# A change to a kernel

A Trainium2 kernel in Tile. Each change is traced through the code before it is run; then its result is given, and at the end why.

## The inputs

From the reference program:

~~~python
D_MODEL = 1024
BATCH = 1
SEQ = 256
DEPTH = 1
LRU_WIDTH = 1024
LRU_HEADS = 16
LRU_HEAD_DIM = LRU_WIDTH // LRU_HEADS
LRU_CONV = 4
LRU_C = 8.0
HYENA_WIDTH = 1024
HYENA_ORDER = 2
HYENA_CONV = 3
FILTER_EMB = 33
FILTER_BANDS = (FILTER_EMB - 1) // 2
FILTER_HIDDEN = 64
DECAY_FAST = 0.3
DECAY_SLOW = 1.5
DECAY_TARGET = 1e-2
N_BRANCHES = 2
IN_COLS = 2 * LRU_WIDTH + (HYENA_ORDER + 1) * HYENA_WIDTH + N_BRANCHES * D_MODEL
N_EXPERTS = 16
CAPACITY_FACTOR = 2
D_FF_EXPERT = 2 * D_MODEL
EPS = 1e-6
DEPTH_2 = 2
CHUNK = 64
N_MEM = 256
HEAD_DIM = 64
A_HEADS = 6
A_WIDTH = A_HEADS * HEAD_DIM
A_DECAY_LORA = 32
A_ICLR_LORA = 32
A_VRES_LORA = 32
A_GATE_LORA = 64
A_GN_EPS = 64e-5
A_PROJ = 3 * A_WIDTH + A_DECAY_LORA + A_ICLR_LORA + A_GATE_LORA
B_HEADS = 6
B_WIDTH = B_HEADS * HEAD_DIM
B_PREV_CHUNKS = 8
B_BAND = (B_PREV_CHUNKS + 1) * CHUNK
REL_MAX = 256
N_REL = CHUNK - 1 + REL_MAX + 1
C_GROUPS = 4
C_GROUP_DIM = 64
C_WIDTH = C_GROUPS * C_GROUP_DIM
X_HEADS = 4
def setup_inputs(seed=0):
    out = dict(first_inputs(seed))
    for name, value in second_inputs(seed + 1).items():
        if name != "x":
            out[name + "_2"] = value
    return out
def setup_inputs(seed=0):
    import zlib
    import numpy as np
    out = dict(_drawn_inputs(seed))
    spreads = {}
    factors = {'g_mix': 3.905,
     'lru_b_r': 8.0,
     'lru_b_i': 8.0,
     'conv_b_b': 8.0,
     'filt_b1': 5.806,
     'filt_b2': 2.816,
     'filt_freq': 8.0,
     'g_ffn': 3.399,
     'g_final': 4.459,
     'a_k_k_2': 8.0,
     'a_gn_b_2': 6.207,
     'b_q_gain_2': 5.756,
     'b_k_gain_2': 5.164,
     'norm_cross_2': 4.269,
     'norm_mem_2': 2.908,
     'x_q_gain_2': 4.378,
     'x_k_gain_2': 4.433}
    for name, (base, spread) in spreads.items():
        noise = np.random.default_rng([zlib.crc32(name.encode()), seed]).standard_normal(out[name].shape)
        drawn = base * np.exp(spread * noise) if base else spread * noise
        out[name] = __import__('jax').numpy.asarray(drawn.astype(out[name].dtype))
    for name, factor in factors.items():
        out[name] = (out[name] * factor).astype(out[name].dtype)
    return out
~~~

## The kernel

This version passes the check below. Parts that the changes do not touch are left out, as marked.

~~~python
import itertools
import math
from contextlib import ExitStack, contextmanager
import numpy as np
import concourse.bass as bass
import concourse.tile as tile
from concourse import mybir
from concourse.masks import make_identity
F32 = mybir.dt.float32
F32R = mybir.dt.float32r
BF16 = mybir.dt.bfloat16
AF = mybir.ActivationFunctionType
OP = mybir.AluOpType
PSUM = bass.MemoryType.PSUM
AX = mybir.AxisListType.X
P = 128
T = 256
D = 1024
KT = 8
# ... lines 20 to 36 left out
def filter_constants():
# ... lines 38 to 42 left out
    lo, hi = math.log(1e-2) / 1.5, math.log(1e-2) / 0.3
# ... lines 44 to 59 left out
CONST2 = [("mask", 128), ("rst", 256), ("inv", 512), ("lev", 160), ("i32", 32), ("bones", 128), ("bones2", 2),
# ... lines 61 to 97 left out
def pack(inputs):
    I = {k: np.asarray(v) for k, v in inputs.items()}
    A = {}
# ... lines 101 to 108 left out
    vec = {
        "g_mix": col(I["g_mix"][0]), "caw": col(I["conv_a_w"][0]), "cab": col(I["conv_a_b"][0]),
        "cbw": col(I["conv_b_w"][0]), "cbb": col(I["conv_b_b"][0]), "br": col(I["lru_b_r"][0]),
        "bi": col(I["lru_b_i"][0]), "lam": col(I["lru_lambda"][0]), "fbias": col(I["filt_bias"][0]),
        "fb1": pad128(I["filt_b1"][0][:, None]), "fb2": np.tile(I["filt_b2"][0][:, None], (2, 1)),
        "ff0": pad128(I["filt_freq"][0, 0][:, None]), "ff1": np.tile(I["filt_freq"][0, 1][:, None], (2, 1)),
# ... lines 115 to 129 left out
    S = lambda n: I[n + "_2"]
# ... lines 131 to 161 left out
    bias = np.full((2, 128, 6, 384), -1e30, np.float32)
# ... lines 163 to 170 left out
    two = lambda v: np.concatenate([v, v])[:, None]
    for l in range(2):
        vec = {n: col(S(n)[l]) for n in ("norm_ffn1", "norm_mix", "norm_cross", "norm_mem", "norm_ffn2")}
        vec.update(mu=col(S("a_mu")[l][np.r_[1152:1280, 384:1152, 0:384]]), w0=col(S("a_w0")[l]), a0=col(S("a_a0")[l]), k_k=col(S("a_k_k")[l]),
                   k_a=col(S("a_k_a")[l]), r_k=col(S("a_r_k")[l].reshape(384)), gn_g=col(S("a_gn_g")[l]),
                   gn_b=col(S("a_gn_b")[l]), v0=col(S("a_v0")[l - 1]) if l else np.zeros((128, 3), np.float32),
                   qg=two(S("b_q_gain")[l]), kg=two(S("b_k_gain")[l]), pscale=col(S("c_pool_scale")[l]),
                   xqg=col(S("x_q_gain")[l]), xkg=col(S("x_k_gain")[l]))
# ... lines 179 to 191 left out
class Net:
    def __init__(s, ctx, tc, A):
        s.tc, s.nc, s.A, s.late = tc, tc.nc, A, ctx
        nc = s.nc
        pool = lambda n, b, **k: ctx.enter_context(tc.tile_pool(name=n, bufs=b, **k))
        s.const = pool("const", 1)
# ... lines 198 to 212 left out
    def bank(s, shape, name="acc"):
        return s.acc.tile(shape, F32, name=name, tag="acc")
    def trb(s, shape, name="trb"):
        return s.tr.tile(shape, F32, name=name, tag="tr")
    def load_vec(s, key, spec, pool=None):
        off, n = offsets(spec)
        t = (pool or s.const).tile([P, n], F32, name=key)
        s.nc.scalar.dma_start(t, s.A[key])
        return lambda name, i=0: t[:, off[name][0] + i:off[name][0] + i + 1], \
            lambda name, a=0, b=None: t[:, off[name][0] + a:off[name][0] + (off[name][1] if b is None else b)]
# ... lines 223 to 245 left out
        s.nc.vector.tensor_tensor(l, src, h.bitcast(F32), op=OP.subtract)
    def rstd(s, src, eps, n=2):
# ... lines 248 to 257 left out
    def rstd_halves(s, src, eps=1e-6):
# ... lines 259 to 314 left out
        ps = s.bank([P, 2, T])
# ... lines 316 to 358 left out
    def first(s):
        with s.tc.tile_pool(name="phmix", bufs=1) as s.sl:
# ... lines 361 to 363 left out
    def mixer(s):
        nc, A, vec = s.nc, s.A, s.nc.vector
        V, VS = s.V1 = s.load_vec("vec1", VEC1, s.sl)
# ... lines 367 to 383 left out
        def siren(lhsT, rhs, n, b, f, o, eng):
# ... lines 385 to 393 left out
            c2 = float(np.float32(np.round((2 * math.pi - c1) * 2.0 ** 22) / 2.0 ** 22))
# ... lines 395 to 410 left out
        for b in range(2):
            cs = slice(512 * b, 512 * b + 512)
# ... lines 413 to 435 left out
        def halves(q, xh, xl, out):
            pe, po = s.bank([P, 512]), s.bank([P, 512])
            for i, (part, x) in enumerate(((dr[0], xh), (dr[1], xh), (dr[0], xl))):
# ... lines 439 to 444 left out
            vec.tensor_tensor(out(1), one, t, op=OP.subtract)
        def spectrum(n, K, *sds):
# ... lines 447 to 450 left out
            def taps(q, b):
                cs = slice(512 * b, 512 * b + 512)
                sd = s.slot(sds[b], "sd", [P, 2, 2, 512], F32R)
                for rr in range(2):
                    ps = s.bank([P, 512])
                    s.mm3(ps, [v[:, rr, :] for v in hr[q]], (w3h[:, cs], w3l[:, cs]), True, True)
                    t = s.tmp([P, 512])
                    vec.tensor_tensor(t, ps, decay[:, rr, cs], op=OP.mult)
                    s.split2(t, sd[:, 0, rr, :], sd[:, 1, rr, :])
                return lambda: halves(q, sd[:, 0], sd[:, 1], lambda f: K[q][:, f, cs])
# ... lines 461 to 470 left out
        def conv(dst, taps, wname, ch0, b):
            nt = 24 if wname == "cbw" else 8
            def evac(ps):
                for c in range(2):
                    y, ch = dst[:, c, :], ch0 + c
                    for sh, i in taps:
                        if sh == 0:
                            nc.scalar.activation(y, ps[:, c, :], AF.Identity, bias=V(b, ch),
                                                 scale=V(wname, nt * i + ch))
                    for sh, i in taps:
                        w = V(wname, nt * i + ch)
# ... lines 482 to 493 left out
        def table(dst, src, fn):
            with after(lasts):
                i = nc.scalar.activation(dst, src, fn)
            return i
        def lru(d, xa, hA, slots, th=None):
            R, G = [s.slot(q, "lru", [P, KT, T]) for q in slots[:2]]
            lw = s.wload(A["lru_w"][d]).rearrange("p (g t c) -> p g t c", g=2, t=8)
            for j in range(4):
                for g, dst, bn in ((0, R, "br"), (1, G, "bi")):
                    ps = s.bank([P, 2, T])
                    for c in range(2):
                        nc.tensor.matmul(ps[:, c, :], lw[:, g, 2 * j + c, :], xa[:, 2 * j + c, :], start=True, stop=True)
                    for c in range(2):
                        k = 2 * j + c
                        lasts.append(nc.scalar.activation(dst[:, k, :], ps[:, c, :], AF.Sigmoid, bias=V(bn, 8 * d + k)))
# ... lines 509 to 511 left out
            for k in range(8):
                lasts.append(nc.scalar.activation(th[:, k, :], R[:, k, :], AF.Tanh, scale=sp[:, 8 * d + k:8 * d + k + 1]))
# ... lines 514 to 516 left out
            for k in range(8):
                with after(lasts):
                    exps.append(nc.scalar.activation(R[:, k, :], R[:, k, :], AF.Exp,
# ... lines 520 to 525 left out
            for j, M in enumerate(Ms):
                vec.scalar_tensor_tensor(M, pair(R, j), 1.0, pair(th, j), op0=OP.add, op1=OP.mult)
# ... lines 528 to 530 left out
            for j, M in enumerate(Ms):
                vec.tensor_scalar(M, M, -1.0, 1.0, op0=OP.mult, op1=OP.add)
                vec.scalar_tensor_tensor(pair(th, j), pair(R, j), 1.0, pair(th, j), op0=OP.add, op1=OP.mult)
                nc.gpsimd.memset(pair(th, j)[:, :, st:st + 1], 1.0)
                vec.tensor_tensor(pair(G, j), pair(G, j), pair(th, j), op=OP.mult)
                for k in (2 * j, 2 * j + 1):
                    if d == 0:
                        vec.tensor_tensor_scan(hA[:, k, :], M[:, k % 2, :], G[:, k, :], 0.0, op0=OP.mult, op1=OP.add)
                    else:
                        vec.tensor_tensor_scan(th[:, k, ::-1], M[:, k % 2, ::-1], G[:, k, ::-1], 0.0,
# ... lines 541 to 544 left out
        def forward(z, K, us, sds):
            def turn(b):
                sd = s.slot(sds[b], "sd", [P, 2, 2, 512], F32R)
                for rr in range(2):
# ... lines 549 to 552 left out
                    vec.tensor_tensor(sd[:, 1, rr, :], ps, sd[:, 0, rr, :].bitcast(F32), op=OP.subtract)
# ... lines 554 to 556 left out
            for b in range(2):
                cs = slice(512 * b, 512 * b + 512)
                U = s.slot(us, "U", [P, 4, 512])
# ... lines 560 to 566 left out
                for f in range(2):
                    ur, ui, kr, ki = U[:, f, :], U[:, 2 + f, :], K[0][:, f, cs], K[1][:, f, cs]
# ... lines 569 to 573 left out
                    vec.tensor_tensor(ur, ur, ki, op=OP.subtract)
# ... lines 575 to 578 left out
                vec.tensor_tensor(K[0][:, 0, cs], r0, r1, op=OP.add)
                nc.gpsimd.tensor_tensor(K[1][:, 0, cs], i0, i1, op=OP.subtract)
                vec.tensor_tensor(K[0][:, 1, cs], r0, r1, op=OP.subtract)
                nc.gpsimd.tensor_tensor(K[1][:, 1, cs], i0, i1, op=OP.add)
                yield
        def backward(n, j, z, K, xg):
            ps = s.bank([P, 2, 2, P])
            for c in range(2):
                ks = slice((2 * j + c) * P, (2 * j + c + 1) * P)
# ... lines 588 to 591 left out
            for c in range(2):
                k = 2 * j + c
                zv = z[:, k, :].rearrange("p (m r) -> p r m", r=2)
                vec.scalar_tensor_tensor(zv, zv, V("fbias", 8 * n + k), ps[:, c], op0=OP.mult, op1=OP.add)
                vec.tensor_tensor(z[:, k, :], z[:, k, :], xg[:, c, :], op=OP.mult)
        def proj(aps, xT, evac):
            for j, ap in enumerate(aps):
                assert s.feed_key() == ap
                yield from s.lin_T_steps(None, xT, evac(j))
        K = [s.slot(f"K{q}", f"K{q}", [P, 2, D]) for q in range(2)]
        z = s.slot("z", "z", [P, KT, T])
        with after(first):
            lam = VS("lam")
            e, q1, q2, pl, sp, sp2 = [s.sm.tile([P, 16], F32, name=f"sv{i}", bufs=1) for i in range(6)]
# ... lines 606 to 677 left out
        K = [s.slot(f"K{q}", f"K{q}", [P, 2, D]) for q in range(2)]
# ... lines 679 to 701 left out
        def w_o(b):
            def evac(t, ps):
                xv = s.x[:, t, 512 * b:512 * b + 512]
                vec.tensor_tensor(xv, xv, ps, op=OP.add)
# ... lines 706 to 714 left out
    def router_start(s):
# ... lines 716 to 721 left out
        s.logits = s.bank([16, T])
        warm = s.sm.tile([1, 1], F32, name="warm", bufs=1)
# ... lines 724 to 736 left out
    def moe(s):
        nc, A = s.nc, s.A
# ... lines 739 to 741 left out
        V, VS = s.V1
        def wload(ap):
# ... lines 744 to 750 left out
            ts = [s.spl.tile([P, 1024], F32, name="wc", tag=n) for n in ("wh", "wl")]
            for c in range(2):
                nc.sync.dma_start(ts[c], ap[:, 1024 * c:1024 * c + 1024])
            return lambda j: ts[j // 2][:, 512 * (j % 2):512 * (j % 2) + 512]
# ... lines 755 to 760 left out
        xs = s.slot("X", "xs", [P, 2, D])
# ... lines 762 to 766 left out
        mx = s.sm.tile([P, 2], F32, name="mx", bufs=1)
        nc.vector.tensor_reduce(mx, pl, axis=AX, op=OP.max, negate=True)
        nc.vector.tensor_tensor(mx, mx, r, op=OP.mult)
        aff = s.slot("hsd01", "aff", [P, 2, E], tag="hsd01")
        sm = s.sm.tile([P, 2], F32, name="smx", bufs=1)
        for t in range(2):
            nc.scalar.activation(aff[:, t, :], pl[:, t, :], AF.Exp, scale=r[:, t:t + 1], bias=mx[:, t:t + 1],
# ... lines 774 to 780 left out
        at = s.slot("hsd10", "affT", [E, T], tag="hsd10")
        nc.scalar.copy(at, pa)
        wk = s.tmp([E, T])
        m8 = s.sm.tile([E, 8], F32, name="m8", bufs=1)
# ... lines 785 to 790 left out
        cnt = s.sm.tile([E, 1], F32, name="cnt", bufs=1)
        nc.vector.tensor_scalar(gt, at, thr, 0.0, op0=OP.is_gt, op1=OP.add, accum_out=cnt)
        nc.vector.tensor_scalar(eq, at, thr, None, op0=OP.is_equal)
# ... lines 794 to 810 left out
        def gather(g, halves=(0, 1)):
            for kk in halves:
                ps = s.bank([P, 4, 4 * C])
# ... lines 814 to 824 left out
        for e in range(E):
            es = slice(e % 4 * C, (e % 4 + 1) * C)
            pg, pu = s.bank([P, 512]), s.bank([P, 512])
# ... lines 828 to 852 left out
            py = [s.bank([P, 512]), s.bank([P, 512])]
            for b in range(2):
                for t in range(4):
                    c = wload(A["w_down"][e, t, b])
                    for j in range(4):
                        nc.tensor.matmul(py[b][32 * j:32 * j + 32, :], ht[:, t, 32 * j:32 * j + 32], c(j),
                                         start=t == 0, stop=t == 3)
            for b in range(2):
                cs = slice(512 * b, 512 * b + 512)
                ye = s.tmp([P, 512])
                nc.scalar.copy(ye, py[b])
                for t in range(2):
                    ps = s.bank([P, 512])
                    nc.tensor.matmul(ps, sc[:, t * P:(t + 1) * P], ye, start=True, stop=True)
                    nc.vector.tensor_tensor(s.x[:, t, cs], s.x[:, t, cs], ps, op=OP.add)
    def ffn(s, l, which, first=False):
        nc, A = s.nc, s.A
        with s.tc.tile_pool(name=f"ph{which}{l}", bufs=1) as ph:
            V = s.V2[l][0]
            wi, wo, wt = A[f"ffn{which}_wi"][l], A[f"ffn{which}_wo"][l], A[f"ffn{which}_wt"][l]
            hT = (ph.tile([P, KT, T], F32R, name="hTh"), ph.tile([P, KT, T], F32R, name="hTl"))
# ... lines 874 to 885 stand in the diff
                r = s.rstd_halves(s.x)
                nc.vector.tensor_tensor(r, r, r1, op=OP.mult)
            hid = (ph.tile([P, 22, T], F32R, name="hidh"), ph.tile([P, 22, T], F32R, name="hidl"))
            def finish(f0, n, hs):
                for a in range(0, n, 2):
                    ps = s.trb([P, 2, T])
                    for j in range(2):
                        for t in range(2):
                            nc.tensor.transpose(ps[:, j, t * P:(t + 1) * P],
                                                hs[t][:, (a + j) * P:(a + j + 1) * P], s.ident)
                    f = f0 + a
                    nc.scalar.copy(hid[0][:, f:f + 2, :], ps)
                    nc.vector.tensor_tensor(hid[1][:, f:f + 2, :], ps, hid[0][:, f:f + 2, :].bitcast(F32),
                                            op=OP.subtract)
            for i in range(5):
                g = {}
                hs = {}
# ... lines 903 to 905 left out
                def ev_up(t, ps):
                    hs[t] = g[t]
# ... lines 908 to 910 left out
                finish(4 * i, 4, hs)
            hs = {}
            def ev_last(t, ps):
                hs[t] = s.tmp([P, 256])
                nc.scalar.activation(hs[t], ps[:, 0:256], AF.Silu, scale=r[:, t:t + 1])
                nc.vector.scalar_tensor_tensor(hs[t], ps[:, 256:512], r[:, t:t + 1], hs[t], op0=OP.mult,
                                               op1=OP.mult)
            s.lin_A([wi[20], wi[21]], hT, 8, ev_last)
            finish(20, 2, hs)
            for b in range(2):
                cs = slice(512 * b, 512 * b + 512)
                s.lin_A([wo[5 * b + i] for i in range(5)] + [wt[b]], hid, 22,
                        lambda t, ps: nc.vector.scalar_tensor_tensor(
                            s.x[:, t, cs], ps, 0.5, s.x[:, t, cs], op0=OP.mult, op1=OP.add))
    def mix(s, l):
        with s.tc.tile_pool(name=f"phm{l}", bufs=1) as s.ph:
# ... lines 927 to 935 left out
    def mix_(s, l):
        nc, A, ph, vec, C2 = s.nc, s.A, s.ph, s.nc.vector, s.C2
        V, VS = s.V2[l]
        w_in, qk = A["w_in_2"][l], A["qkv2"][l]
        flat = lambda t: t.rearrange("p a b -> p (a b)")
        ch = lambda t: t.rearrange("p q (c t) -> p q c t", t=64)
# ... lines 942 to 945 left out
        s.to_T(s.x, lambda k: V("norm_mix", k), *hT)
# ... lines 947 to 954 left out
        om = s.sm.tile([P, 10], F32, name="om", bufs=1)
        vec.tensor_scalar(om, VS("mu"), -1.0, 1.0, op0=OP.mult, op1=OP.add)
        X, Kk, Vv, R = pa[:, 0], pa[:, 1:4], pa[:, 4:7], pa[:, 7:10]
        def feat(j):
            def evac(ps):
                raw = s.tmp([P, 2, T])
                vec.tensor_tensor(raw, ps, rsb2, op=OP.mult)
                for c in range(2):
                    i = 2 * j + c
                    y = pa[:, i, :]
                    nc.scalar.activation(y, raw[:, c, :], AF.Copy, scale=om[:, i:i + 1])
                    vec.scalar_tensor_tensor(y[:, 1:], raw[:, c, :T - 1], V("mu", i), y[:, 1:],
                                             op0=OP.mult, op1=OP.add)
# ... lines 968 to 980 stand in the diff
        nc.scalar.activation(X[64:128, :], X[64:128, :], AF.Sigmoid)
        nc.scalar.activation(X[0:32, :], X[0:32, :], AF.Tanh)
        feat(1)
        for i, (dst, bn_) in enumerate(((cl, "w0"), (a, "a0"), (g, None))):
            for q in range(3):
                ps = s.trb([P, T])
                nc.tensor.matmul(ps, ups[:, i, q * P:(q + 1) * P], X, start=True, stop=True)
                if bn_:
                    nc.scalar.activation(dst[:, q, :], ps, AF.Sigmoid, bias=V(bn_, q))
                else:
                    vec.tensor_copy(dst[:, q, :], ps)
        for q in range(3):
            vec.tensor_scalar(kn[:, q, :], Kk[:, q, :], V("k_k", q), None, op0=OP.mult)
        nc.gpsimd.tensor_tensor(tt, kn, kn, op=OP.mult)
        feat(2)
        p12 = s.trb([P, 2, 6])
        for t in range(2):
            for q in range(3):
                nc.tensor.matmul(p12[:, t, 2 * q:2 * q + 2], tt[:, q, t * P:(t + 1) * P], C2("bones2"),
                                 start=True, stop=True)
        ms = s.sm.tile([P, 2, 6], F32, name="kkms", bufs=1)
# ... lines 1002 to 1005 left out
        for q in range(3):
            vec.tensor_scalar(tt[:, q, :], a[:, q, :], -1.0, V("k_a", q), op0=OP.add, op1=OP.mult)
        vec.scalar_tensor_tensor(flat(Kk), flat(tt), 1.0, flat(Kk), op0=OP.add, op1=OP.mult)
        logw = tt
        vec.tensor_scalar(flat(logw), flat(cl), -math.exp(-0.5), None, op0=OP.mult)
        for q in range(3):
            vec.tensor_tensor_scan(cl[:, q, :], C2("rst"), logw[:, q, :], 0.0, op0=OP.mult, op1=OP.add)
# ... lines 1013 to 1018 left out
        if l == 0:
            vec.tensor_copy(s.vfirst, Vv)
        else:
# ... lines 1022 to 1030 left out
            nc.gpsimd.tensor_tensor(df, s.vfirst, Vv, op=OP.subtract)
        e1 = ph.tile([P, 3, T], F32, name="e1")
        e2, e3 = cl, logw
        vec.tensor_tensor(flat(e3), flat(cl), flat(logw), op=OP.subtract)
        feat(4)
        for q in range(3):
            ps = s.trb([P, T])
            nc.tensor.matmul(ps, C2("hexp")[:, q * P:(q + 1) * P], rsT, start=True, stop=True)
            vec.tensor_tensor(kn[:, q, :], kn[:, q, :], ps, op=OP.mult)
        if l:
            for q in range(3):
                ps = s.trb([P, T])
                nc.tensor.matmul(ps, v_up[:, q * P:(q + 1) * P], vd, start=True, stop=True)
                sg = s.tmp([P, T])
                nc.scalar.activation(sg, ps, AF.Sigmoid, bias=V("v0", q))
                vec.tensor_tensor(df[:, q, :], df[:, q, :], sg, op=OP.mult)
                vec.tensor_tensor(Vv[:, q, :], Vv[:, q, :], df[:, q, :], op=OP.add)
# ... lines 1048 to 1057 stand in the diff
            vec.scalar_tensor_tensor(rk[q], R[:, q, :], V("r_k", q), Kk[:, q, :], op0=OP.mult, op1=OP.mult)
        u = ph.tile([P, 2, T], F32, name="u")
        s.lin_T(w_in[5], hT, lambda ps: vec.tensor_tensor(u, ps, rsb2, op=OP.mult))
        for t in range(2):
            ps = s.trb([P, 3, P])
# ... lines 1063 to 1068 left out
        for q in range(3):
            ps = s.trb([P, T])
            nc.tensor.matmul(ps, C2("bones"), rk[q], start=True, stop=True)
            vec.tensor_tensor(bn[:, q, :], ps, Vv[:, q, :], op=OP.mult)
        for par in range(2):
            sel = lambda t: ch(t)[:, :, par::2, :]
            jb = 1 - par
            vec.tensor_tensor(BK[:, :, par::2, jb, :], sel(a), sel(e2), op=OP.mult)
            nc.gpsimd.tensor_tensor(BK[:, :, par::2, 1 - jb, :], sel(Kk), sel(e2), op=OP.mult)
        eC = s.sm.tile([P, 3, 4], F32, name="eC", bufs=1)
        vec.tensor_copy(eC, ch(e1)[:, :, :, 63])
        pooled = s.pooling(ph, u)
        v3 = ph.tile([P, 2, 384], F32, name="v3")
        ss = s.sm.tile([P, 2, 2, 6], F32, name="ssqk", bufs=1)
        qrs = s.sm.tile([P, 2, 2, 6], F32, name="qrs", bufs=1)
        qms = s.sm.tile([P, 2, 2, 6], F32, name="qms", bufs=1)
        qkn = ph.tile([P, 2, 2, 384], F32, name="qkn", tag="S")
        def ev_qk(i):
            def evac(t, ps):
# ... lines 1088 to 1090 left out
                vec.tensor_reduce(ss[:, i, t, :], sq.rearrange("p (h d) -> p h d", h=6), axis=AX, op=OP.add)
# ... lines 1092 to 1097 left out
        for q in range(3):
            ps = s.trb([P, 4, P])
            for c in range(4):
                nc.tensor.transpose(ps[:, c, :], BK[:, q, c].rearrange("p j t -> p (j t)"), s.ident)
            nc.scalar.copy(BKt[:, q], ps)
        O = ph.tile([P, 6, 4, P], F32, name="Om", tag="O")
        for q in range(3):
            for cp in range(2):
# ... lines 1106 to 1113 stand in the diff
                lambda t, ps: nc.scalar.activation(v3[:, t, :], ps, AF.Copy, scale=r[:, t:t + 1]), cols=384)
        bias = [s.wload2(A["bias2_0"][l], 768).rearrange("p (h k) -> p h k", h=6),
                s.wload2(A["bias2_1"][l], 1536).rearrange("p (h k) -> p h k", h=6)]
        yh = ph.tile([P, KT, T], F32R, name="yh", tag="hTh")
        yl = ph.tile([P, KT, T], F32R, name="yl", tag="hTl")
        ps = s.bank([P, 2, T])
        for ti in range(2):
            nc.tensor.matmul(ps[:, ti, :], pool_w[:, ti, :], pooled[:, ti, :], start=True, stop=True)
        for ti in range(2):
            nc.scalar.activation(yh[:, ti, :], ps[:, ti, :], AF.Copy, scale=V("pscale", ti))
            vec.scalar_tensor_tensor(yl[:, ti, :], ps[:, ti, :], V("pscale", ti), yh[:, ti, :].bitcast(F32),
                                     op0=OP.mult, op1=OP.subtract)
        W64 = ph.tile([P, 12, 2, 64], F32, name="W64")
        akv = ph.tile([P, 2, 6, 64], F32, name="akv", tag="e1")
        s.weave(s.inverse(ph, O, UV, W64, akv), s.attention(ph, V, qkn, qrs, v3, bias, yh, yl), 5)
        fill = s.w_out(l, yh, yl)
        for n in s.chunks(ph, V, O, UV, W64, akv, AR, BKt, eC, bn, g, yh, yl):
# ... lines 1131 to 1133 left out
    def w_out(s, l, yh, yl):
        nc = s.nc
        wo = s.A["w_out_2"][l]
        pss = [[s.bank([P, 512]) for t in range(2)] for b in range(2)]
        def part(w, a):
            return [v.rearrange("p (k c) -> p k c", c=512) for v in s.wsplit(w[:, 1024 * a:1024 * a + 1024])]
        def mms(b, hl, kk, n):
            for t in range(2):
                sl = slice(t * P, (t + 1) * P)
# ... lines 1143 to 1157 left out
        for b in range(2):
# ... lines 1159 to 1161 left out
            for t in range(2):
                xv = s.x[:, t, 512 * b:512 * b + 512]
                nc.vector.tensor_tensor(xv, xv, pss[b][t], op=OP.add)
    def inverse(s, ph, O, UV, W64, akv):
        nc, vec, C2 = s.nc, s.nc.vector, s.C2
        ck = lambda gi, cp: 2 * cp + (1 if gi < 2 else 0)
        G = 6
# ... lines 1169 to 1172 left out
        for gi in range(4):
            ps_ = slice(32 * gi, 32 * gi + 32)
# ... lines 1175 to 1177 left out
        def prod(lhs, rhs):
            ps = s.bank([P, G, 32])
            for it in range(G):
                for gi in range(4):
                    sl = slice(32 * gi, 32 * gi + 32)
# ... lines 1183 to 1186 left out
        i32 = C2("i32").unsqueeze(1).to_broadcast([P, G, 32])
        lev = lambda i, n: C2("lev")[:, 32 * i:32 * i + 32].unsqueeze(1).to_broadcast([P, n, 32])
        Q = s.tmp([P, 12, 32])
        vec.tensor_tensor(Q, X32, lev(0, 12), op=OP.mult)
# ... lines 1191 to 1194 left out
        for cp in range(2):
            pk = s.bank([P, 6, 64])
            for c in (2 * cp, 2 * cp + 1):
                us = slice(64, P) if c % 2 == 0 else slice(0, 64)
                for h in range(6):
                    nc.tensor.matmul(pk[us, h, :], O[:, h, c, 0:64], UV[:, c, h, :], start=True, stop=True)
# ... lines 1201 to 1215 left out
        pz = s.bank([P, 12, 32])
        for it in range(12):
            h, cp = it // 2, it % 2
            for b in range(2):
                r0, r1 = slice(64 * b, 64 * b + 32), slice(64 * b + 32, 64 * b + 64)
                nc.tensor.matmul(pz[r1, it, :], O[r0, h, ck(2 * b, cp), 32:64], V32[it // G][r0, it % G, :],
                                 start=True, stop=True, tile_position=(64 * b, 64 * b + 32))
        for b in range(2):
            r0, r1 = slice(64 * b, 64 * b + 32), slice(64 * b + 32, 64 * b + 64)
            for j in range(2):
                it = slice(G * j, G * j + G)
# ... lines 1227 to 1230 left out
        pw = s.bank([P, 12, 32])
        for it in range(12):
            for b in range(2):
                r0, r1 = slice(64 * b, 64 * b + 32), slice(64 * b + 32, 64 * b + 64)
                nc.tensor.matmul(pw[r0, it, :], Z32[it // G][r1, it % G, :], W32[it // G][r1, it % G, :],
                                 start=True, stop=True, tile_position=(64 * b + 32, 64 * b))
        for b in range(2):
            r0 = slice(64 * b, 64 * b + 32)
            vec.tensor_copy(W64[r0, :, 1 - b, 32:64], pw[r0])
# ... lines 1240 to 1248 stand in the diff
            yb = slice(64 * (c % 2), 64 * (c % 2) + 64)
            rt = akv[:, c // 2]
# ... lines 1251 to 1257 stand in the diff
                        nc.gpsimd.tensor_scalar(Me[:, q, :], M[:, q, :], eC[:, q, c:c + 1], None, op0=OP.mult)
                yield 0
            pu = s.trb([P, 6, 64])
            for h, q, hp in hd:
                nc.tensor.matmul(pu[us, h, :], W64[:, 2 * h + c // 2, c % 2, :], rt[:, h, :], start=True, stop=True)
            vec.tensor_copy(UV[us, c], pu[us])
            yield int(c > 0)
            py = s.bank([P, 6, 64])
            pm = s.bank([P, 3, 64])
            if c < 3:
                for h, q, hp in hd:
# ... lines 1269 to 1275 stand in the diff
                    e = eC[:, q, c:c + 1]
                    if c:
                        vec.scalar_tensor_tensor(M[:, q, :], pm[:, q, :], e, Me[:, q, :], op0=OP.mult, op1=OP.add)
                    else:
                        vec.tensor_scalar(M[:, q, :], pm[:, q, :], e, None, op0=OP.mult)
            nc.scalar.copy(y[yb, c // 2], py[yb])
            if c % 2:
                yt = y[:, c // 2]
                mean = s.sm.tile([P, 6], F32, name="gmean")
                vec.tensor_reduce(mean, yt, axis=AX, op=OP.add)
                vec.tensor_scalar(mean, mean, 1.0 / 64, None, op0=OP.mult)
                vec.tensor_tensor(yt, yt, mean.unsqueeze(2).to_broadcast([P, 6, 64]), op=OP.subtract)
# ... lines 1288 to 1290 left out
                vec.tensor_reduce(var, sq, axis=AX, op=OP.add)
# ... lines 1292 to 1294 left out
        for q in range(3):
# ... lines 1296 to 1298 left out
                                    s.ident)
            o = s.tmp([P, T])
            nc.scalar.activation(o, ps, AF.Identity, bias=V("gn_b", q), scale=V("gn_g", q))
            vec.tensor_tensor(o, o, bn[:, q, :], op=OP.add)
            vec.tensor_tensor(o, o, g[:, q, :], op=OP.mult)
# ... lines 1304 to 1313 stand in the diff
                b = qkn[:, i, t, :].rearrange("p (h d) -> p h d", h=6)
                vec.tensor_tensor(b, b, rs[:, i, t, :].unsqueeze(2).to_broadcast([P, 6, 64]), op=OP.mult)
# ... lines 1316 to 1327 stand in the diff
            nk = P * (t + 1)
            S = ph.tile([P, 6, nk], F32, name="S", tag="S" if t else "ekn")
            hb = 512 // nk
            mx = s.sm.tile([P, 6], F32, name="amx")
            sm = s.sm.tile([P, 6], F32, name="asm")
            for h0 in range(0, 6, hb):
# ... lines 1334 to 1340 stand in the diff
                for h in range(h0, h0 + n):
                    nc.scalar.activation(S[:, h, :], S[:, h, :], AF.Exp, bias=mx[:, h:h + 1], accum_out=sm[:, h:h + 1])
                yield
            Ss.append(S)
            sums.append(sm)
        for t in range(2):
            S, sm = Ss[t], sums[t]
            vec.reciprocal(sm, sm)
            for h in range(6):
                vec.tensor_scalar(S[:, h, :], S[:, h, :], sm[:, h:h + 1], None, op0=OP.mult)
            yield
            PT = ph.tile([P, t + 1, 6, P], F32, name="PT", tag="BK")
            for kt in range(t + 1):
                for h0 in (0, 3):
                    ps = s.trb([P, 3, P])
                    for h in range(3):
                        nc.tensor.transpose(ps[:, h, :], S[:, h0 + h, kt * P:(kt + 1) * P], s.ident)
                    nc.scalar.copy(PT[:, kt, h0:h0 + 3, :], ps)
                yield
            ps = s.bank([P, 3, P])
            for h in range(6):
                hp = slice(64 * (h % 2), 64 * (h % 2) + 64)
                for kt in range(t + 1):
                    nc.tensor.matmul(ps[hp, h // 2, :], v3[:, kt, 64 * h:64 * h + 64], PT[:, kt, h, :],
                                     start=kt == 0, stop=kt == t)
            ts = slice(t * P, (t + 1) * P)
            nc.scalar.copy(yh[:, 2:5, ts], ps)
            vec.tensor_tensor(yl[:, 2:5, ts], ps, yh[:, 2:5, ts].bitcast(F32), op=OP.subtract)
            yield
    def pooling(s, ph, u):
        nc = s.nc
        s1, s2 = s.tmp([P, 2, T]), s.tmp([P, 2, T])
        add = lambda dst, src, w, pr, ti: (
            nc.gpsimd.tensor_tensor(dst[pr, ti, w:], src[pr, ti, w:], src[pr, ti, :T - w], op=OP.add),
            nc.gpsimd.tensor_scalar(dst[pr, ti, :w], src[pr, ti, :w], 1.0, None, op0=OP.mult))
        al, hi = slice(0, P), slice(64, P)
        two = slice(0, 2)
        add(s1, u, 1, al, two)
        add(s2, s1, 2, hi, 0)
        add(s2, s1, 2, al, 1)
# ... lines 1381 to 1392 stand in the diff
            V, VS = s.V2[l]
            def normed(src, name, tg):
                o = (ph.tile([P, KT, T], F32R, name=tg + "h"), ph.tile([P, KT, T], F32R, name=tg + "l"))
                s.to_T(src, lambda k: V(name, k), *o)
                return o, s.rstd_halves(src)
            mem = ph.tile([P, 2, D], F32, name="mem")
            nc.gpsimd.dma_start(mem, A["mem"])
            mT, rm = normed(mem, "norm_mem", "mT")
            def proj(w, xT, r, gname, f, dst):
                n = ph.tile([P, 2, D], F32, name="pn", tag="pn")
# ... lines 1403 to 1416 left out
                for kp in range(4):
# ... lines 1418 to 1422 left out
                    for j in range(2):
                        vec.tensor_scalar(dst[:, 2 * kp + j, :], ps[:, j, :], V(gname, j), f, op0=OP.mult, op1=OP.mult)
            wkv = A["x_wkv"][l]
            kT = ph.tile([P, KT, T], F32, name="kT")
            proj(wkv, mT, rm, "xkg", 1.0, kT)
            vt = ph.tile([P, 2, D], F32, name="vt")
# ... lines 1429 to 1434 left out
            qT = ph.tile([P, KT, T], F32, name="qT")
            proj(A["x_wq"][l], hT, rx, "xqg", 1.0 / 16, qT)
            values(1)
            PT = ph.tile([P, 2, 4, T], F32, name="PT", tag="PT")
            for t in range(2):
                S = ph.tile([P, 4, T], F32, name=f"S{t}", tag="pn")
                mx = s.sm.tile([P, 4], F32, name="xmx")
                sm = s.sm.tile([P, 4], F32, name="xsm")
                for hh in range(2):
                    ps = s.bank([P, 2, T])
                    for j in range(2):
                        h = 2 * hh + j
                        for d in range(2):
                            nc.tensor.matmul(ps[:, j, :], qT[:, 2 * h + d, t * P:(t + 1) * P], kT[:, 2 * h + d, :],
                                             start=d == 0, stop=d == 1)
                    vec.tensor_reduce(mx[:, 2 * hh:2 * hh + 2], ps, axis=AX, op=OP.max, negate=True)
                    for j in range(2):
                        h = 2 * hh + j
                        nc.scalar.activation(S[:, h, :], ps[:, j, :], AF.Exp, bias=mx[:, h:h + 1],
                                             accum_out=sm[:, h:h + 1])
                vec.reciprocal(sm, sm)
                for h in range(4):
                    vec.tensor_scalar(S[:, h, :], S[:, h, :], sm[:, h:h + 1], None, op0=OP.mult)
                for m in range(2):
                    ps = s.trb([P, 4, P])
                    for h in range(4):
                        nc.tensor.transpose(ps[:, h, :], S[:, h, m * P:(m + 1) * P], s.ident)
                    nc.scalar.copy(PT[:, m, :, t * P:(t + 1) * P], ps)
            oT = (ph.tile([P, KT, T], F32R, name="oTh", tag="hTh"), ph.tile([P, KT, T], F32R, name="oTl", tag="hTl"))
            for h in range(4):
                ps = s.bank([P, 2, T])
# ... lines 1466 to 1470 left out
                vec.tensor_tensor(oT[1][:, 2 * h:2 * h + 2, :], ps, oT[0][:, 2 * h:2 * h + 2, :].bitcast(F32),
                                  op=OP.subtract)
            wo = A["x_wo"][l]
            for b in range(2):
                cs = slice(512 * b, 512 * b + 512)
                s.lin_A([wo[2 * b], wo[2 * b + 1]], oT, 8,
                        lambda t, ps: vec.tensor_tensor(s.x[:, t, cs], s.x[:, t, cs], ps, op=OP.add))
    def second_setup(s):
        nc = s.nc
        s.V2 = []
        for l in range(2):
# ... lines 1482 to 1491 stand in the diff
            s.ffn(l, 1, l == 0)
            s.mix(l)
            s.cross(l)
            s.ffn(l, 2)
def tile_net(tc, A, out):
    with ExitStack() as ctx:
# ... lines 1498 to 1500 left out
        for b in range(2):
            cs = slice(512 * b, 512 * b + 512)
            tc.nc.sync.dma_start(out.rearrange("o (t p) d -> p (o t) d", p=P)[:, :, cs], n.x[:, :, cs])
def kernel(**inputs):
# ... lines 1505 to 1507 left out
    arrays, A = {}, {}
    for name, a in pack(inputs).items():
        arrays[f"in_{name}_dram"] = a
        A[name] = nc.dram_tensor(f"in_{name}_dram", a.shape, mybir.dt.from_np(a.dtype), kind="ExternalInput").ap()
    out = nc.dram_tensor("out_0_dram", (1, T, D), F32, kind="ExternalOutput").ap()
# ... lines 1513 to 1516 left out
~~~

## The check

Each version is built for the chip and then run in the instruction-level simulator with its race detector on. The run must end, and the outputs must be finite and agree with the reference within bounds. A version can fail by a data race, a semaphore race, a deadlock, NaN or inf, wrong values, a read of memory that it has not written, or a refusal by the build. The simulator fills memory that was never written with NaN and refuses most reads of bytes that still belong to an earlier tile. Tile gives a tile its slot at its first write; tiles of one tag take their slots in the order in which the code first writes them, while other ready work may be reordered; a deadlock over slots is found when the kernel is built.

## Change 1, to the kernel above

~~~diff
--- before.py
+++ after.py
@@ -874,12 +874,10 @@
             s.to_T(s.x, lambda k: s.gfg[:, k:k + 1] if first else V(f"norm_ffn{which}", k), *hT)
             r = s.rstd_halves(s.x)
             if first:
-                gf = ph.tile([P, D], F32, name="gf")
-                nc.scalar.dma_start(gf, A["g_final"])
                 for b in range(2):
                     for t in range(2):
                         xv = s.x[:, t, 512 * b:512 * b + 512]
-                        nc.gpsimd.tensor_tensor(xv, xv, gf[:, 512 * b:512 * b + 512], op=OP.mult)
+                        (nc.gpsimd if t else nc.vector).tensor_tensor(xv, xv, s.gf[:, 512 * b:512 * b + 512], op=OP.mult)
                 r1 = r
                 nc.scalar.activation(s.x[:, 0, :], s.x[:, 0, :], AF.Copy, scale=r1[:, 0:1])
                 nc.vector.tensor_scalar(s.x[:, 1, :], s.x[:, 1, :], r1[:, 1:2], None, op0=OP.mult)
@@ -968,13 +966,9 @@
             s.lin_T(w_in[j], hT, evac)
         a, cl, kn, tt = [ph.tile([P, 3, T], F32, name=n, tag=n) for n in ("ea", "ecl", "ekn", "ett")]
         g = ph.tile([P, 3, T], F32, name="g")
-        AR = ph.tile([P, 3, 4, 2, 2, 64], F32, name="ARt")
+        AR = ph.tile([P, 3, 4, 2, 64], F32, name="ARt")
         BK = ph.tile([P, 3, 4, 2, 64], F32, name="BK")
         UV = ph.tile([P, 4, 6, 64], F32, name="UV")
-        for p in range(2):
-            op_ = slice(64 - 64 * p, 128 - 64 * p)
-            for q in range(3):
-                nc.gpsimd.memset(AR[op_, q, :, p], 0.0)
         nc.gpsimd.memset(UV[64:128, 0::2], 0.0)
         nc.gpsimd.memset(UV[0:64, 1::2], 0.0)
         feat(0)
@@ -1048,10 +1042,8 @@
         nc.scalar.activation(flat(e1), flat(cl), AF.Exp)
         nc.scalar.activation(flat(e3), flat(e3), AF.Exp)
         nc.scalar.activation(flat(e2), flat(cl), AF.Exp, scale=-1.0)
-        for p in range(2):
-            hp = slice(64 * p, 64 * p + 64)
-            vec.scalar_tensor_tensor(AR[hp, :, :, p, 0, :], ch(kn)[hp], -1.0, ch(e3)[hp], op0=OP.mult, op1=OP.mult)
-            nc.gpsimd.tensor_tensor(AR[hp, :, :, p, 1, :], ch(R)[hp], ch(e1)[hp], op=OP.mult)
+        vec.scalar_tensor_tensor(AR[:, :, :, 0, :], ch(kn), -1.0, ch(e3), op0=OP.mult, op1=OP.mult)
+        nc.gpsimd.tensor_tensor(AR[:, :, :, 1, :], ch(R), ch(e1), op=OP.mult)
         nc.gpsimd.tensor_tensor(flat(a), flat(kn), flat(a), op=OP.mult)
         rk = [s.tmp([P, T]) for q in range(3)]
         for q in range(3):
@@ -1106,8 +1098,10 @@
                 ps = s.bank([P, 2, 2, P])
                 for c in range(2):
                     cc = 2 * cp + c
-                    nc.tensor.matmul(ps[:, c].rearrange("p h n -> p (h n)"), BK[:, q, cc].rearrange("p j t -> p (j t)"),
-                                     AR[:, q, cc].rearrange("p h j t -> p (h j t)"), start=True, stop=True)
+                    for h in range(2):
+                        hp = slice(64 * h, 64 * h + 64)
+                        nc.tensor.matmul(ps[:, c, h, :], BK[hp, q, cc].rearrange("p j t -> p (j t)"),
+                                         AR[hp, q, cc].rearrange("p j t -> p (j t)"), start=True, stop=True)
                 vec.tensor_tensor(O[:, 2 * q:2 * q + 2, 2 * cp:2 * cp + 2, :].rearrange("p h c n -> p c h n"), ps,
                                   C2("mask").unsqueeze(1).unsqueeze(1).to_broadcast([P, 2, 2, P]), op=OP.mult)
         s.lin_A([qk[4], qk[5]], hT, 8,
@@ -1240,9 +1234,9 @@
         yield
     def chunks(s, ph, V, O, UV, W64, akv, AR, BKt, eC, bn, g, yh, yl):
         nc, vec = s.nc, s.nc.vector
-        M = ph.tile([P, 3, 64], F32, name="M")
-        Me = ph.tile([P, 3, 64], F32, name="Me")
-        y = ph.tile([P, 2, 6, 64], F32, name="y")
+        MM = ph.tile([P, 2, 3, 64], F32, name="M", tag="ett")
+        M, Me = MM[:, 0], MM[:, 1]
+        y = ph.tile([P, 2, 6, 64], F32, name="y", tag="ecl")
         hd = [(h, h // 2, slice(64 * (h % 2), 64 * (h % 2) + 64)) for h in range(6)]
         for c in range(4):
             us = slice(64, P) if c % 2 == 0 else slice(0, 64)
@@ -1251,7 +1245,7 @@
             if c:
                 pr = s.trb([P, 6, 64])
                 for h, q, hp in hd:
-                    nc.tensor.matmul(pr[us, h, :], AR[:, q, c, h % 2, 0, :], M[:, q, :], start=True, stop=True)
+                    nc.tensor.matmul(pr[us, h, :], AR[hp, q, c, 0, :], M[hp, q, :], start=True, stop=True)
                 vec.tensor_tensor(rt[us], rt[us], pr[us], op=OP.add)
                 if c < 3:
                     for q in range(3):
@@ -1269,7 +1263,7 @@
                     nc.tensor.matmul(pm[hp, q, :], BKt[:, q, c, hp], UV[:, c, h, :], start=True, stop=True)
             for h, q, hp in hd:
                 if c:
-                    nc.tensor.matmul(py[yb, h, :], AR[:, q, c, h % 2, 1, :], M[:, q, :], start=True, stop=False)
+                    nc.tensor.matmul(py[yb, h, :], AR[hp, q, c, 1, :], M[hp, q, :], start=True, stop=False)
                 nc.tensor.matmul(py[yb, h, :], O[:, h, c, 64:128], UV[:, c, h, :], start=c == 0, stop=True)
             if c < 3:
                 for q in range(3):
@@ -1304,10 +1298,8 @@
             s.split2(o, yh[:, 5 + q, :], yl[:, 5 + q, :])
     def attention(s, ph, V, qkn, rs, v3, bias, yh, yl):
         nc, vec = s.nc, s.nc.vector
-        qT = ph.tile([P, 3, 2, T], F32, name="qT")
-        kT = ph.tile([P, 3, T], F32, name="kT")
-        nc.gpsimd.memset(qT[64:128, :, 0, :], 0.0)
-        nc.gpsimd.memset(qT[0:64, :, 1, :], 0.0)
+        qT = ph.tile([P, 3, T], F32, name="qT")
+        kT = ph.tile([P, 3, T], F32, name="kT", tag="ett")
         for t in range(2):
             for i, gn, f in ((0, "qg", 0.125), (1, "kg", 1.0)):
                 ts = slice(t * P, (t + 1) * P)
@@ -1316,12 +1308,7 @@
                 ps = s.trb([P, 3, P])
                 for q in range(3):
                     nc.tensor.transpose(ps[:, q, :], qkn[:, i, t, q * P:(q + 1) * P], s.ident)
-                if i:
-                    vec.tensor_scalar(kT[:, :, ts], ps, V(gn), f, op0=OP.mult, op1=OP.mult)
-                else:
-                    for p in range(2):
-                        hp = slice(64 * p, 64 * p + 64)
-                        vec.tensor_scalar(qT[hp, :, p, ts], ps[hp], V(gn)[hp], f, op0=OP.mult, op1=OP.mult)
+                vec.tensor_scalar((kT if i else qT)[:, :, ts], ps, V(gn), f, op0=OP.mult, op1=OP.mult)
                 yield
         Ss, sums = [], []
         for t in range(2):
@@ -1334,7 +1321,8 @@
                 n = min(hb, 6 - h0)
                 ps = s.bank([P, n, nk])
                 for h in range(h0, h0 + n):
-                    nc.tensor.matmul(ps[:, h - h0, :], qT[:, h // 2, h % 2, t * P:(t + 1) * P], kT[:, h // 2, :nk],
+                    hp = slice(64 * (h % 2), 64 * (h % 2) + 64)
+                    nc.tensor.matmul(ps[:, h - h0, :], qT[hp, h // 2, t * P:(t + 1) * P], kT[hp, h // 2, :nk],
                                      start=True, stop=True)
                 vec.tensor_tensor(S[:, h0:h0 + n, :], ps, bias[t][:, h0:h0 + n, :], op=OP.add)
                 vec.tensor_reduce(mx[:, h0:h0 + n], S[:, h0:h0 + n, :], axis=AX, op=OP.max, negate=True)
@@ -1381,12 +1369,11 @@
         add(s1, s2, 4, al, 1)
         add(s2, s1, 8, hi, 1)
         inv = s.C2("inv").rearrange("p (k t) -> p k t", k=2)
-        pooled = ph.tile([P, 2, T], F32, name="pooled")
         lo = slice(0, 64)
-        for pr, ti, src in ((lo, 0, s1), (hi, 0, s2), (lo, 1, s1), (hi, 1, s2)):
-            nc.gpsimd.tensor_tensor(pooled[pr, ti, :], src[pr, ti, :], inv[pr, ti, :], op=OP.mult)
-        nc.gpsimd.tensor_tensor(pooled, pooled, u, op=OP.subtract)
-        return pooled
+        for pr, src in ((lo, s1), (hi, s2)):
+            nc.gpsimd.tensor_tensor(src[pr], src[pr], inv[pr], op=OP.mult)
+            nc.gpsimd.tensor_tensor(u[pr], src[pr], u[pr], op=OP.subtract)
+        return u
     def cross(s, l):
         nc, A, vec = s.nc, s.A, s.nc.vector
         with s.tc.tile_pool(name=f"phx{l}", bufs=1) as ph:
@@ -1482,10 +1469,12 @@
             s.V2.append(s.load_vec(f"vec2_{l}", VEC2))
         s.gfg = s.const.tile([P, KT], F32, name="gfg")
         nc.gpsimd.tensor_tensor(s.gfg, s.V1[1]("g_final"), s.V2[0][1]("norm_ffn1"), op=OP.mult)
-        c2, cs = s.load_vec("const2", CONST2)
-        s.C2 = lambda name: cs(name)
+        s.gf = s.const.tile([P, D], F32, name="gf")
+        nc.scalar.dma_start(s.gf, s.A["g_final"])
     def second_alloc(s):
-        s.vfirst = s.late.enter_context(s.tc.tile_pool(name="late", bufs=1)).tile([P, 3, T], F32, name="vfirst")
+        late = s.late.enter_context(s.tc.tile_pool(name="late", bufs=1))
+        s.vfirst = s.gf[:, 0:3 * T].rearrange("p (q t) -> p q t", t=T)
+        s.C2 = s.load_vec("const2", CONST2, late)[1]
     def second(s):
         s.second_alloc()
         for l in range(2):
~~~

### Trace

1. The hunks in order.
- `ffn`: the local `gf` and its DMA go; the multiply reads `s.gf`, on VectorE for t=0 and GpSimd for t=1.
- `mix_`: `AR` shrinks from [P,3,4,2,2,64] to [P,3,4,2,64]; its six memsets go.
- `AR` is written by two full-partition instructions.
- The `O` matmuls into `ps = s.bank([P, 2, 2, P])` split per head, operands on partitions `hp`.
- `chunks`: `M` and `Me` become halves of `MM`, tag "ett"; `y` takes tag "ecl".
- The `pr` and `py` matmuls read `AR[hp, ...]` and `M[hp, ...]`.
- `attention`: `qT` becomes [P,3,T] with no memsets; `kT` takes tag "ett"; one `tensor_scalar` writes either.
- The score matmuls read `qT[hp, ...]` and `kT[hp, ...]`.
- `pooling`: `pooled` goes; `s1`, `s2` and `u` are updated in place.
- `second_setup`: `s.gf` [P,D] in the const pool; `const2` moves to pool "late"; `s.vfirst` becomes a view of `s.gf`.

2. Is `s.gf` overwritten before its last read? It is written by `nc.scalar.dma_start(s.gf, s.A["g_final"])`, and read only under `if first:`, that is `s.ffn(l, 1, l == 0)` at l=0. `s.vfirst = s.gf[:, 0:3 * T]` covers columns 0:768 of 1024. It is written by `vec.tensor_copy(s.vfirst, Vv)` in `s.mix(0)`, after that ffn, and read at l=1. It is one tile, so Tile tracks the write after the reads. Both engines get SBUF operands only, since `xv` and `s.gf` are SBUF. The order `s.ffn(l, 1, l == 0)` then `s.mix(l)` settles it.

3. Is `s.C2` set before use? `second` calls `s.second_alloc()` before its loop, and `mix_` fetches `s.C2` inside that loop. Any earlier user would lie in lines that are left out. For space, the const pool gains 4096 bytes per partition and loses `const2`, and phm loses 6144 (`AR`), 3072 (`qT`), 3072 (`kT`), 3072 (`M`, `Me`), 3072 (`y`) and 2048 (`pooled`). The total cannot be formed.

4. Is all of `AR` written? `AR[:, :, :, 0, :]` and `AR[:, :, :, 1, :]` each have shape [P,3,4,64], as do `ch(kn)` and `ch(R)`. Together they cover the tile, so the removed memsets leave no unwritten byte. The memsets carried read-after-write waits on `AR` itself, for the matmuls that read it. The sums also agree: the old contraction over 128 partitions had zeros outside `hp`, which equals a contraction over `hp` alone.

5. Where do the new `O` matmuls run and land? The tile `ps` is [P,2,2,128] fp32, 512 values, 2048 bytes per partition: exactly one bank. Trip q=0, cp=0:
- c=0, h=0: `BK[0:64, 0, 0]`, `AR[0:64, 0, 0]`, output columns 0:128.
- c=0, h=1: `BK[64:128, 0, 0]`, `AR[64:128, 0, 0]`, output columns 128:256.
- c=1, h=0: partitions 0:64, columns 256:384.
- c=1, h=1: partitions 64:128, columns 384:512.

The last trip, q=2, cp=1, repeats this with cc=2,3. The stationary operand has 128 columns (j t), so every output spans partitions 0:128, all four quadrants. The Trainium skill's "TensorE: Matmul & The Clock Gate" states that the row tile follows the partition where the operands start, and that small-K matmuls in distinct row groups run concurrently, starting a few nanoseconds apart. So h=0 is row tile 0 and h=1 is row tile 64, back to back on TensorE.

6. Does anything keep those two writes apart? The Trainium skill's "PSUM — Partial Sum Buffer" states that different row tiles may not access one bank at the same time, that software must synchronise them, and that two such writes into one bank and quadrant raise a collision. The outputs `ps[:, c, 0, :]` and `ps[:, c, 1, :]` use disjoint columns and the inputs use disjoint partitions, so no data dependency links them. Tile gives two TensorE instructions queue order only. Matmuls start and end in program order, but that order does not stop the two from overlapping in time. No line places a wait between h=0 and h=1, and both share the one tile `ps`. This is a bank conflict on the first trip.

7. Do the tiled matmuls in `inverse` contradict step 6? In `pz`, row tile 0 writes `pz[32:64]` and row tile 64 writes `pz[96:128]`. In `pw`, row tile 32 writes partitions 0:32 and row tile 96 writes 64:96. Each row tile keeps to its own quadrant there, whereas the new matmuls share all four quadrants. Step 6 stands.

8. The same pattern in the other hunks.
- Scores, t=0: nk=128, hb=4, `ps` [P,4,128] is one bank; h=0..3 alternate row tiles 0, 64, 0, 64 over all partitions. For t=1: nk=256, hb=2, pairs (0,1), (2,3), (4,5), each with two row tiles in one bank.
- `pr`, c=1: `us` = 0:64, `pr` [P,6,64] is 1536 bytes, one bank; h=0..5 alternate row tiles onto quadrants 0 and 1. For c=2, `us` = 64:128, quadrants 2 and 3.
- `py`: a K=64 matmul is followed by a full-row matmul on the same columns, then the next head.

The first two, at least, are further conflicts. All come later than the `O` loop in program order.

9. Tag "ett", bufs=1, 3072 bytes: `tt`, then `kT`, then `MM`. `tt` is also `logw` and `e3`; its last printed read is `ch(e3)` in the `AR` write, before `attention`. `kT` is last read by the score matmuls, inside `s.weave(...)`. `MM` is first written at c=0 by `vec.tensor_scalar(M[:, q, :], pm[:, q, :], e, ...)`, after the weave. `MM` is 1536 bytes and fits. `Me` is written at c=1 from `M` before its read in the same trip. No cycle over the slot appears in the printed lines.

10. Tag "ecl": `cl` is also `e2`, last read by `sel(e2)` in the `BK` writes. `y` [P,2,6,64] is 3072 bytes and is first written by `nc.scalar.copy(y[yb, c // 2], py[yb])` in `chunks`. The slot is free by then.

11. `qT` and `kT`: t=0,1 write columns 0:128 and 128:256 on all partitions, from PSUM on VectorE with one pointer scalar, which is legal. The dropped memsets covered halves that no longer exist.

12. `pooling`: the old table was (lo,0,s1), (hi,0,s2), (lo,1,s1), (hi,1,s2), so lo always used `s1` and hi always `s2`. The new loop reads `s1[0:64]` and `s2[64:128]` for both ti. `add(s1, u, 1, al, two)` writes the first; `add(s2, s1, 2, hi, 0)` and `add(s2, s1, 2, al, 1)` write the second. `u[pr] = src[pr] - u[pr]` keeps the old sign, and all reads of `u` in `add` precede it. The values are unchanged.

13. Weighing. The aliases, tags, shapes and arithmetic close on printed lines. The open fault is the set of unordered TensorE writes from row tiles 0 and 64 into one bank and quadrant. It is met first in the `O` loop of `mix_` at l=0, q=0, cp=0, then in the score and `pr` matmuls. The printed lines show no operand that breaks a hardware rule at build time. The forecast is a failure by PSUM bank conflict, a data race.

Verdict before the run: it fails with a data race (chance of passing: 12 in 100).

### Result

The version failed with a data race.

~~~text
PsumBankConflict: PSUM bank conflict (core 0): PE WRITE(acc_8861) and the earlier PE WRITE(acc_8861) both use PSUM bank 1, partitions 0-31, and nothing orders them: the earlier instruction is PE instruction #5196 and engine PE is only synchronized with PE instructions through #5151. PSUM collision: two Tensor Engine matmuls from different row tiles (stationary operands at SBUF partitions 0 and 64, tiling mode 64x128) write the same PSUM bank quadrant (partitions 0-127 and 0-127) without ordering. The PE array runs different row tiles of one tiling mode concurrently; on trn2 this is NRT error 1004 (PSUM_COLLISION) at 4 or more fp32 columns per matmul and silently wrong sums at 1-2 columns.
Prior Instruction I-8862 :  PE Matmult out=[dt.float32@acc_8861_set:[[512, 128], [1, 128]]] in=[dt.float32@ARt_8155_set:[[1536, 64], [1, 128]], dt.float32@BK_8156_set:[[1536, 64], [1, 128]]] start_tensor_calc=True stop_tensor_calc=True tile_size=(64, 128) tile_position=(0, 0) 
Current Instruction I-8863 :  PE Matmult out=[dt.float32@acc_8861_set+128:[[512, 128], [1, 128]]] in=[dt.float32@ARt_8155_set+98304:[[1536, 64], [1, 128]], dt.float32@BK_8156_set+98304:[[1536, 64], [1, 128]]] start_tensor_calc=True stop_tensor_calc=True tile_size=(64, 128) tile_position=(64, 0) 
~~~

## Trying a fix

Steps 5 and 6 found this fault: I-8862 and I-8863 are the h=0 and h=1 `O` matmuls, row tiles 0 and 64 of mode 64x128, both in `acc_8861`. A repair can give each row tile its own bank, in step 8's scores, `pr` and `py` too.

~~~diff
--- before.py
+++ after.py
@@ -1095,14 +1095,11 @@
         O = ph.tile([P, 6, 4, P], F32, name="Om", tag="O")
         for q in range(3):
-            for cp in range(2):
-                ps = s.bank([P, 2, 2, P])
-                for c in range(2):
-                    cc = 2 * cp + c
-                    for h in range(2):
-                        hp = slice(64 * h, 64 * h + 64)
-                        nc.tensor.matmul(ps[:, c, h, :], BK[hp, q, cc].rearrange("p j t -> p (j t)"),
-                                         AR[hp, q, cc].rearrange("p j t -> p (j t)"), start=True, stop=True)
-                vec.tensor_tensor(O[:, 2 * q:2 * q + 2, 2 * cp:2 * cp + 2, :].rearrange("p h c n -> p c h n"), ps,
-                                  C2("mask").unsqueeze(1).unsqueeze(1).to_broadcast([P, 2, 2, P]), op=OP.mult)
+            for h in range(2):
+                hp = slice(64 * h, 64 * h + 64)
+                ps = s.bank([P, 4, P])
+                for c in range(4):
+                    nc.tensor.matmul(ps[:, c, :], BK[hp, q, c].rearrange("p j t -> p (j t)"),
+                                     AR[hp, q, c].rearrange("p j t -> p (j t)"), start=True, stop=True)
+                vec.tensor_tensor(O[:, 2 * q + h], ps, C2("mask").unsqueeze(1).to_broadcast([P, 4, P]), op=OP.mult)
         s.lin_A([qk[4], qk[5]], hT, 8,
                 lambda t, ps: nc.scalar.activation(v3[:, t, :], ps, AF.Copy, scale=r[:, t:t + 1]), cols=384)
@@ -1244,8 +1241,9 @@
             rt = akv[:, c // 2]
             if c:
-                pr = s.trb([P, 6, 64])
-                for h, q, hp in hd:
-                    nc.tensor.matmul(pr[us, h, :], AR[hp, q, c, 0, :], M[hp, q, :], start=True, stop=True)
-                vec.tensor_tensor(rt[us], rt[us], pr[us], op=OP.add)
+                for p in range(2):
+                    pr = s.trb([P, 3, 64])
+                    for h, q, hp in hd[p::2]:
+                        nc.tensor.matmul(pr[us, q, :], AR[hp, q, c, 0, :], M[hp, q, :], start=True, stop=True)
+                    vec.tensor_tensor(rt[us, p::2], rt[us, p::2], pr[us], op=OP.add)
                 if c < 3:
                     for q in range(3):
@@ -1257,13 +1255,15 @@
             vec.tensor_copy(UV[us, c], pu[us])
             yield int(c > 0)
-            py = s.bank([P, 6, 64])
             pm = s.bank([P, 3, 64])
             if c < 3:
                 for h, q, hp in hd:
                     nc.tensor.matmul(pm[hp, q, :], BKt[:, q, c, hp], UV[:, c, h, :], start=True, stop=True)
-            for h, q, hp in hd:
-                if c:
-                    nc.tensor.matmul(py[yb, h, :], AR[hp, q, c, 1, :], M[hp, q, :], start=True, stop=False)
-                nc.tensor.matmul(py[yb, h, :], O[:, h, c, 64:128], UV[:, c, h, :], start=c == 0, stop=True)
+            for p in range(2):
+                py = s.bank([P, 3, 64])
+                for h, q, hp in hd[p::2]:
+                    if c:
+                        nc.tensor.matmul(py[yb, q, :], AR[hp, q, c, 1, :], M[hp, q, :], start=True, stop=False)
+                    nc.tensor.matmul(py[yb, q, :], O[:, h, c, 64:128], UV[:, c, h, :], start=c == 0, stop=True)
+                nc.scalar.copy(y[yb, c // 2, p::2], py[yb])
             if c < 3:
                 for q in range(3):
@@ -1273,5 +1273,4 @@
                     else:
                         vec.tensor_scalar(M[:, q, :], pm[:, q, :], e, None, op0=OP.mult)
-            nc.scalar.copy(y[yb, c // 2], py[yb])
             if c % 2:
                 yt = y[:, c // 2]
@@ -1318,14 +1317,15 @@
             mx = s.sm.tile([P, 6], F32, name="amx")
             sm = s.sm.tile([P, 6], F32, name="asm")
-            for h0 in range(0, 6, hb):
-                n = min(hb, 6 - h0)
-                ps = s.bank([P, n, nk])
-                for h in range(h0, h0 + n):
-                    hp = slice(64 * (h % 2), 64 * (h % 2) + 64)
-                    nc.tensor.matmul(ps[:, h - h0, :], qT[hp, h // 2, t * P:(t + 1) * P], kT[hp, h // 2, :nk],
+            for h0 in [a for p in range(2) for a in range(p, 6, 2 * hb)]:
+                h1 = min(h0 + 2 * hb, 6)
+                heads = range(h0, h1, 2)
+                hp = slice(64 * (h0 % 2), 64 * (h0 % 2) + 64)
+                ps = s.bank([P, len(heads), nk])
+                for j, h in enumerate(heads):
+                    nc.tensor.matmul(ps[:, j, :], qT[hp, h // 2, t * P:(t + 1) * P], kT[hp, h // 2, :nk],
                                      start=True, stop=True)
-                vec.tensor_tensor(S[:, h0:h0 + n, :], ps, bias[t][:, h0:h0 + n, :], op=OP.add)
-                vec.tensor_reduce(mx[:, h0:h0 + n], S[:, h0:h0 + n, :], axis=AX, op=OP.max, negate=True)
-                for h in range(h0, h0 + n):
+                vec.tensor_tensor(S[:, h0:h1:2, :], ps, bias[t][:, h0:h1:2, :], op=OP.add)
+                vec.tensor_reduce(mx[:, h0:h1:2], S[:, h0:h1:2, :], axis=AX, op=OP.max, negate=True)
+                for h in heads:
                     nc.scalar.activation(S[:, h, :], S[:, h, :], AF.Exp, bias=mx[:, h:h + 1], accum_out=sm[:, h:h + 1])
                 yield
~~~

Every half-row matmul now shares its tile only with its own row tile, or with full-row matmuls in `py`. A reused bank waits for its VectorE or ScalarE reader. The `O` loop still takes six tiles. Each `pr` or `py` half is read before the next half is needed, so no cycle over slots appears. Scores at t=1 take four tiles and one more `yield`. The mixed row sizes in `py` and the left-out `weave` remain the risks, and they look modest. Chance of passing: 77 in 100.

The patched version passed the check.

The run bears out parity grouping as the cure, with the reduced `AR` and every other part of the change kept; the patched version was not run on a chip. No wait is written between the row tiles: each gets a tile of its own, and two live tiles never share a bank. The price is a second `py` tile per chunk, a second `pr` tile in chunks 1 to 3 and a fourth score tile at t=1. The score, `pr` and `py` hunks were not run alone, so no run proves their need. The run settles for this check the doubts about the left-out `weave` and the mixed row sizes in `py`, and the claim about slots, which rested on left-out pool sizes.

## Why change 1 failed

The rule comes from the Trainium skill's "PSUM — Partial Sum Buffer": two matmuls from different row tiles of one tiling mode must not write one bank and quadrant at the same time, and software must keep them apart; disjoint columns do not help. Before the change, the zeros in `AR` and `qT` let full-row matmuls serve each head, so no two row tiles shared these banks. A chip would be harmed: at 128 columns, that page gives error 1004.

The trace in hindsight. The forecast was right, and by the real cause. Steps 5 and 6 decided it. One number is false: step 3 gives 3072 bytes for `M` and `Me`, but each [P, 3, 64] fp32 tile takes 768 bytes per partition, 1536 for the two, the size that step 9 gives for `MM`. The forecast did not rest on it. The patched version keeps the `s.gf` alias, tags "ett" and "ecl" and the in-place pooling, which settles the questions of steps 2, 3, 9, 10, 11 and 12 for the check. Steps 3, 9 and 10 rested partly on left-out lines (earlier users of `s.C2`, other reads of `tt` and `cl`). The failing run stopped at the `O` loop, so the conflicts that step 8 adds for the scores and `pr` were never reported by a run; the patched version removes those pairings too.

To carry over. When a change replaces a zero-padded 128-row matmul by matmuls on partition slices, list for each PSUM tile the row tiles that write it and the quadrants they cover. Two row tiles of one tiling mode on one bank and quadrant with no wait between them can collide even on disjoint columns; grouping the heads by row tile, one bank each, keeps the slices and removes the collision.
